# A change to a kernel

A Trainium2 kernel in Tile. Each change is traced through the code before it is run; then its result is given, and at the end why.

## The inputs

From the reference program:

~~~python
D_MODEL = 1024
BATCH = 1
SEQ = 256
DEPTH = 1
DEC_BATCH = 1
DEC_SEQ = 1024
PAST_LEN = 128
N_GROUPS = 4
D_POOL = D_MODEL
D_CONV = D_MODEL
D_FNET = D_MODEL
G_POOL = D_POOL // N_GROUPS
G_FNET = D_FNET // N_GROUPS
POOL_WINDOWS = (2, 4, 8, 16)
CONV_WIDTH = 31
CONV_PAD = CONV_WIDTH // 2
D_FF = 4 * D_MODEL
D_PLE = 256
N_BRANCH = 3
D_IN = D_POOL + 2 * D_CONV + D_FNET + N_BRANCH * D_MODEL
SPLITS = (D_POOL, D_POOL + 2 * D_CONV, D_POOL + 2 * D_CONV + D_FNET)
EPS = 1e-6
kernel_name = "hybrid_pool_conv_fourier_encoder"
_first_inputs = setup_inputs
_narrow_inputs = setup_inputs
~~~

The reference program's inputs, by name, type and shape:

~~~text
x_prompt: float32 [1, 256, 1024]
x_sample: float32 [1, 1024, 1024]
p_prompt: float32 [1, 1, 256, 256]
p_sample: float32 [1, 1, 1024, 256]
norm_mix_g: float32 [1, 1024]
w_in: float32 [1, 1024, 7168]
b_gate: float32 [1, 3072]
pool_w: float32 [1, 4, 256, 256]
pool_scale: float32 [1, 1024]
conv_w: float32 [1, 31, 1024]
conv_b: float32 [1, 1024]
conv_ln_g: float32 [1, 1024]
conv_ln_b: float32 [1, 1024]
conv_out_w: float32 [1, 1024, 1024]
fnet_w: float32 [1, 4, 256, 256]
w_o: float32 [1, 1024, 1024]
norm_ff_g: float32 [1, 1024]
w_ff1: float32 [1, 1024, 4096]
w_ff2: float32 [1, 4096, 1024]
norm_ple_g: float32 [1, 1024]
w_ple_gate: float32 [1, 1024, 1024]
w_ple_proj: float32 [1, 256, 1024]
final_norm_g: float32 [1024]
~~~

## The kernel

This version passes the check below. Parts that the changes do not touch are left out, as marked.

~~~python
from collections import deque
import numpy as np
import concourse.bass as bass
import concourse.tile as tile
from concourse import mybir
F32 = mybir.dt.float32
F32R = mybir.dt.float32r
AF = mybir.ActivationFunctionType
ALU = mybir.AluOpType
P = 128
KT = 8
S = 1024
R = 256
T = S + R
SLOT = 1288
WIDE = 1328
GAP = 15
TAPS = 31
HT = (TAPS + 1) // 2
HV = 664
HC = 648
NH = T // 2
HB = ((0, 0, 320), (512, 320, 320))
NB = ((0, 512), (512, 512), (1024, 256))
EW, OW = 642, 638
EPS = 1e-6
V_GMIX, V_GFF, V_GPLE, V_GFIN, V_BG, V_PS, V_CB, V_LG, V_LB, V_CWT = 0, 8, 16, 24, 32, 56, 64, 72, 80, 88
NV = V_CWT + KT * TAPS
NEDGE = 4 * 40
NCONST = NV + P + 10 + 1 + 4 + NEDGE
class Weights:
    def __init__(self, nc, pool, units):
        self.nc, self.pool, self.units = nc, pool, units
        self.raw, self.split = {}, {}
        self.loaded = self.prepared = self.at = 0
    def load(self, upto, parts=1):
        todo = []
        while self.loaded < min(upto, len(self.units)):
            i = self.loaded
            if self.units[i][1] is not None:
                self.raw[i] = self.pool.tile([P, 1024], F32, tag="wr", bufs=2, name=f"wr{i}")
# ... lines 42 to 50 left out
    def load_into(self, tiles):
        for t in tiles:
            self.nc.sync.dma_start(out=t[:, :1024], in_=self.units[self.loaded][1])
            self.raw[self.loaded] = t[:, :1024]
            self.loaded += 1
    def prepare_parts(self, parts):
        raw = self.raw.pop(self.prepared)
        hi, lo = self.operands()
        for c in range(0, 1024, 1024 // parts):
            cols = slice(c, c + 1024 // parts)
            self.nc.vector.tensor_copy(out=hi[:, cols], in_=raw[:, cols])
            self.nc.vector.tensor_tensor(out=lo[:, cols], in0=raw[:, cols], in1=hi[:, cols].bitcast(F32),
                                         op=ALU.subtract)
            yield
    def operands(self):
        i = self.prepared
        self.prepared += 1
        self.split[i] = tuple(self.pool.tile([P, 1024], F32R, tag=t, bufs=3, name=f"{t}{i}") for t in ("wh", "wl"))
        return self.split[i]
    def prepare(self, upto):
        nc = self.nc
        while self.prepared < min(upto, len(self.units)):
            i = self.prepared
            self.load(i + 1)
            raw = self.raw.pop(i)
            eng = self.units[i][0]
            hi, lo = self.operands()
            if eng in "dq":
                nc.vector.tensor_copy(out=hi, in_=raw)
            else:
                nc.scalar.activation(out=hi, in_=raw, func=AF.Copy)
            (nc.gpsimd if eng in "pq" else nc.vector).tensor_tensor(
                out=lo, in0=raw, in1=hi[:, :].bitcast(F32), op=ALU.subtract)
    def next(self, ahead=2, loads=3):
        i = self.at
        self.at += 1
        self.prepare(i + 1 + ahead)
        self.load(i + loads + ahead)
        return self.split.pop(i)
def trunk_tile(tc, nc, a):
    from contextlib import ExitStack
    with ExitStack() as ctx:
        _trunk(ctx, tc, nc, a)
def _trunk(ctx, tc, nc, a):
    from contextlib import ExitStack
    cp = ctx.enter_context(tc.tile_pool(name="const", bufs=1))
    wp = ctx.enter_context(tc.tile_pool(name="wts", bufs=2))
    bp = ctx.enter_context(tc.tile_pool(name="big", bufs=1))
    dp = ctx.enter_context(tc.tile_pool(name="spill", bufs=1, space=bass.MemoryType.DRAM))
    psum = {}
    def psum_pools(stack, n, **pools):
        psum.clear()
        for name, (banks, bufs) in pools.items():
            pool_ = stack.enter_context(tc.tile_pool(name=f"{name}{n}", bufs=bufs, space=bass.MemoryType.PSUM,
                                                     reuse_waits="tile"))
            psum[name] = pool_, banks
    stage_psum = ExitStack()
    psum_pools(stage_psum, 0, mm=(3, 2), sm=(1, 2))
    ctx.enter_context(tc.manual_schedule(engines={mybir.EngineType.SP}))
    dve, act, pe, pool, sp = nc.vector, nc.scalar, nc.tensor, nc.gpsimd, nc.sync
    BUFS = dict(R=16, F=8, v=2, c=2, q=2, s=3)
    count = [0]
    def slot(tag, dt=F32, name="x"):
        count[0] += 1
        cols = WIDE if tag in "vc" else SLOT
        return bp.tile([P, cols], dt, tag=tag, bufs=BUFS[tag], name=f"{name}{count[0]}")
    def spill(cols, name):
        count[0] += 1
        return dp.tile([P, cols], F32, tag=f"{name}{count[0]}", name=f"d_{name}{count[0]}")
    def psum_tile(tag):
        count[0] += 1
        pool_, banks = psum[tag]
        return pool_.tile([P, 512 * banks], F32, tag=tag, name=f"{tag}{count[0]}")
    def mm_psum():
        return psum_tile("mm")
    def sm_psum():
        return psum_tile("sm")
    def f32(ap):
        return ap.bitcast(F32)
    cst = cp.tile([P, NCONST], F32, name="cst")
    o = NV
    ident = cst[:, o:o + P]
    o += P
    mhalf = cst[:, o:o + 10]
    o += 10
    ones_col = cst[:, o:o + 1]
# ... lines 137 to 140 left out
    mean_col = cp.tile([P, 1], F32, name="mean_col")
    dve.memset(mean_col, 1.0 / 1024.0)
    def vec(base, i):
        return cst[:, base + i:base + i + 1]
    bg = deque()
    def pump(budget):
        while bg and budget > 0:
            try:
                budget -= next(bg[0])
            except StopIteration:
                bg.popleft()
    def drain():
        pump(1e9)
    def passes(ps, w, x, wc, xo, blocks, first, last, between=None, resumed=False):
        (wh, wl), (xh, xl) = w, x
        for n, (ww, xx) in enumerate(((wh, xh), (wh, xl), (wl, xh))):
            for po, xb, size in blocks:
                ins = pe.matmul(ps[:, po:po + size], ww[:, wc:wc + P], xx[:, xo + xb:xo + xb + size],
                                start=first and n == 0, stop=last and n == 2, skip_group_check=resumed)
                if between:
                    next(between, None)
        return ins
    TB = tuple((b, b, n) for b, n in NB)
    def mtile(ps, w, xs, wcs, blocks=TB, xo=0, first=True, last=True):
        for j, (x, wc) in enumerate(zip(xs, wcs)):
            passes(ps, w, x, wc, xo, blocks, first and j == 0, last and j == len(xs) - 1)
    def split(src, tag, name, cols=T, lo_tag=None, eng=dve):
        hi = slot(tag, dt=F32R, name=name + "h")
        lo = slot(lo_tag or tag, dt=F32R, name=name + "l")
        act.activation(out=hi[:, :cols], in_=src[:, :cols], func=AF.Copy)
        eng.tensor_tensor(out=lo[:, :cols], in0=src[:, :cols], in1=f32(hi[:, :cols]), op=ALU.subtract)
        return hi, lo
    def half_operand(src, tag, name, eng=dve):
        t = slot(tag, dt=F32R, name=name)
        hi, lo = t[:, :NH], t[:, NH:2 * NH]
        act.activation(out=hi, in_=src, func=AF.Copy)
        eng.tensor_tensor(out=lo, in0=src, in1=f32(hi), op=ALU.subtract)
        return hi, lo
    def by_blocks(x):
        return x.rearrange("p (b c) -> p b c", c=NH // 2)
    def half_of(ps):
        return ps[:, :1024].rearrange("p (b c) -> p b c", c=512)[:, :, :NH // 2]
    def token_rsqrt(ss, lo=0, hi=T):
        n = (hi - lo) // P
        pc = sm_psum()
        for _ in token_sums(pc, ss, lo, hi):
            pass
        return rsqrt_of(pc, n)
    def token_sums(pc, ss, lo=0, hi=T):
        for j in range((hi - lo) // P):
            pe.matmul(pc[:, j:j + 1], ss[:, lo + j * P:lo + (j + 1) * P], ones_col, start=True, stop=True)
            yield
    def rsqrt_of(pc, n):
        count[0] += 1
        c = cp.tile([P, 10], F32, tag="cmp", bufs=2, name=f"cmp{count[0]}")
        r = cp.tile([P, 10], F32, tag="cmr", bufs=2, name=f"cmr{count[0]}")
        dve.tensor_scalar(out=c[:, :n], in0=pc[:, :n], scalar1=1.0 / 1024.0, scalar2=EPS,
                          op0=ALU.mult, op1=ALU.add)
        pool.tensor_tensor(out=r[:, :n], in0=c[:, :n], in1=mhalf[:, :n], op=ALU.pow)
        return r
    def token_rows(r, dst, lo=0, hi=T, by_dma=True):
        n = (hi - lo) // P
        if by_dma:
            ps = sm_psum()
            pe.matmul(ps[:n, :P], r[:, :n], ident, start=True, stop=True)
            count[0] += 1
            rt = cp.tile([10, P], F32, tag="cmt", bufs=1, name=f"cmt{count[0]}")
            act.activation(out=rt[:n, :], in_=ps[:n, :P], func=AF.Copy)
            d = dp.tile([1, T], F32, tag=f"rt{count[0]}", name=f"d_rt{count[0]}")
            sp.dma_start(out=d[:, lo:hi].rearrange("o (j p) -> (o j) p", p=P), in_=rt[:n, :])
            sp.dma_start(out=dst[:, lo:hi], in_=d[:, lo:hi].to_broadcast([P, hi - lo]))
            return
        for j0 in range(0, n, 4):
            ps = sm_psum()
            m = min(4, n - j0)
            for j in range(m):
                pe.matmul(ps[:, j * P:(j + 1) * P], r[:, j0 + j:j0 + j + 1].to_broadcast([P, P]), ident,
                          start=True, stop=True)
            act.activation(out=dst[:, lo + j0 * P:lo + (j0 + m) * P], in_=ps[:, :m * P], func=AF.Copy)
    def token_stat(ss, dst, by_dma=True):
        token_rows(token_rsqrt(ss), dst, by_dma=by_dma)
    def stat_steps(ss, dst, k0, k1):
        r = []
        return {k0: lambda: r.append(token_rsqrt(ss)), k1: lambda: token_rows(r[0], dst)}
# ... lines 225 to 242 left out
    def row_tile(name):
        count[0] += 1
        return cp.tile([P, T], F32, tag="rb", bufs=1, name=f"{name}_{count[0]}")
    wpool = wp
    W = Weights(nc, wpool, units)
    K8 = [k * P for k in range(KT)]
    def pool_raw(b, tag):
        t = slot(tag, name="wpr")
        sp.dma_start(out=t[:, :1024], in_=a["w_pool"][b])
        return t
    PARTS = (slice(0, 512), slice(512, T)), (slice(0, T),)
# ... lines 254 to 264 left out
    F = []
    for k in range(KT):
        t = slot("F", name="xT")
        sp.dma_start(out=t[:, :T], in_=a["xT"][k])
        F.append(t)
    sp.dma_start(out=cst, in_=a["cst"])
    wpr = pool_raw(0, "s")
    W.load(4)
    rb = row_tile("rb")
    proj_d = spill(8 * T, "proj")
    ph, mw_t, mw_d, X = [], [], [], []
    ss = slot("c", name="ss")
    def square(k):
        if k == 0:
            act.activation(out=ss[:, :T], in_=F[k][:, :T], func=AF.Square)
        else:
            sq = slot("v", name="sq")
            if k == 1:
                pool.tensor_tensor(out=sq[:, :T], in0=F[k][:, :T], in1=F[k][:, :T], op=ALU.mult)
            else:
                act.activation(out=sq[:, :T], in_=F[k][:, :T], func=AF.Square)
            dve.tensor_tensor(out=ss[:, :T], in0=ss[:, :T], in1=sq[:, :T], op=ALU.add)
    def proj(ps, w, i, k, between=None):
        passes(ps, w, ph[k], k * 512 + (i % 4) * P, 0, TB, k == 0, k == 1, between)
    prj = {}
    def proj_out(i, ps):
        st = slot("R" if i < 5 else "s", name="prj")
        act.activation(out=st[:, :T], in_=ps[:, :T], func=AF.Copy)
        prj[i] = st
    def proj_spill(i):
        sp.dma_start(out=proj_d[:, i * T:(i + 1) * T], in_=prj.pop(i)[:, :T])
# ... lines 296 to 308 left out
    def channel_map_out(g, pm_, ps_):
        t = slot("cv"[g % 2], dt=F32R, name="mw")
        for src, h, l, n in ((pm_[:, :512], t[:, :512], t[:, 512:1024], 512),
                             (ps_[:4], mid[0][:4, g * 256:(g + 1) * 256], mid[1][:4, g * 256:(g + 1) * 256], 256)):
            act.activation(out=h, in_=src, func=AF.Copy)
            dve.tensor_tensor(out=l, in0=src, in1=f32(h), op=ALU.subtract)
        mw_t.append(t)
    def xn_scale(k):
        dve.scalar_tensor_tensor(out=F[k][:, :T], in0=F[k][:, :T], scalar=vec(V_GMIX, k), in1=rb,
                                 op0=ALU.mult, op1=ALU.mult)
    def pool_slots():
        return slot("R", dt=F32R, name="wph"), slot("R", dt=F32R, name="wpl")
    def pool_split(raw, hi, lo):
        dve.tensor_copy(out=hi[:, :1024], in_=raw[:, :1024])
        dve.tensor_tensor(out=lo[:, :1024], in0=raw[:, :1024], in1=f32(hi[:, :1024]), op=ALU.subtract)
# ... lines 324 to 326 left out
        ps = mm_psum()
# ... lines 328 to 351 left out
        sp.dma_start(out=pool_in[g].rearrange("p (n x) -> p n x", n=2)[:, :, cols],
                     in_=st[:, :1024].rearrange("p (n x) -> p n x", n=2))
    def map_step(g, w):
        return g, *channel_map(g, w, sm_psum(), sm_psum()[:, :256])
    xnh = []
    def xn_hi(k):
        hi = slot("R", dt=F32R, name="xnh")
        xnh.append(hi)
        return act.activation(out=hi[:, :T], in_=F[k][:, :T], func=AF.Copy)
    def xn_lo(k, eng=dve):
        lo = slot("R", dt=F32R, name="xnl")
        ins = eng.tensor_tensor(out=lo[:, :T], in0=F[k][:, :T], in1=f32(xnh[k][:, :T]), op=ALU.subtract)
        X.append((xnh[k], lo))
        return ins
    E = mybir.EngineType
    with tc.manual_schedule(engines={E.PE, E.DVE, E.Activation, E.Pool}):
# ... lines 368 to 375 left out
        for _ in steps:
# ... lines 377 to 382 left out
        pss = [mm_psum(), mm_psum()]
# ... lines 384 to 402 left out
        def proj_tile(i):
            ps = mm_psum()
            proj(ps, w, i, 0)
            proj(ps, w, i, 1)
            return ps
# ... lines 408 to 412 left out
        ps = proj_tile(4)
# ... lines 414 to 425 left out
        ps = mm_psum()
# ... lines 427 to 429 left out
        ps = mm_psum()
# ... lines 431 to 503 left out
    msp_d = dp.tile([16, 1024], F32, tag="msp", name="d_msp")
# ... lines 505 to 526 left out
    def pooled(i, u):
# ... lines 528 to 530 left out
        bufs = [slot("c", name="w1"), slot("c", name="w2")]
# ... lines 532 to 550 left out
        yield 1.8
    def pair(xs, blocks=TB, between=()):
        between = dict(between)
        ws = [W.next(), W.next(1)]
        pss = [mm_psum(), mm_psum()]
# ... lines 556 to 565 left out
    def single():
        w = W.next()
        ps = mm_psum()
        for j in range(KT):
            ins = passes(ps, w, X[j], K8[j], 0, TB, j == 0, j == KT - 1)
            if j in inside:
                with tc.issue_after(ins.ins):
                    inside.pop(j)()
        return ps
    def up_evac(i, ps):
        u = slot("v", name="up")
        for c0, c1 in ((0, 8), (1032, 1040), (1296, 1304)):
            pool.memset(u[:, c0:c1], 0.0)
        act.activation(out=u[:, 8:1032], in_=ps[:, :S], func=AF.Copy)
        act.activation(out=u[:, 1040:1296], in_=ps[:, S:T], func=AF.Copy)
        return u
    gate_d = []
    def gate(i):
        ps = single()
        st = slot("s", name="gt")
        act.activation(out=st[:, :T], in_=ps[:, :T], func=AF.Sigmoid, bias=vec(V_BG, i))
        d = spill(T, "gate")
        act.dma_start(out=d, in_=st[:, :T])
        gate_d.append(d)
    Z = []
    def zsplit(k):
        Z.append(split(F[k], "svcqFFFF"[k], "z", lo_tag="svcqFFFs"[k]))
        yield 1.4
    def fold_weights(g):
        p, m = slot("s", name="wf"), slot("s", name="wf")
        act.dma_start(out=p[:, :1024], in_=w_in[16 + 2 * g])
        act.dma_start(out=m[:, :1024], in_=w_in[17 + 2 * g])
        t = row_tile("wf")
        dve.tensor_tensor(out=t[:, :1024], in0=p[:, :1024], in1=m[:, :1024], op=ALU.add)
        yield 1.14
        dve.tensor_tensor(out=m[:, :1024], in0=p[:, :1024], in1=m[:, :1024], op=ALU.subtract)
        act.dma_start(out=folded[g], in_=t[:, :1024])
        act.dma_start(out=folded[4 + g], in_=m[:, :1024])
        yield 1.14
    fold_q = [fold(k) for k in range(KT)]
    for i, ps in enumerate(pss_u):
# ... lines 607 to 611 left out
        ps = single()
# ... lines 613 to 625 left out
    EB = ((0, 0, 322), (512, 322, 320))
    OB = ((0, 0, 320), (512, 320, 318))
    u_d = {}
    def u_evac(key, ps, blocks, cols):
# ... lines 630 to 634 left out
        if key == ("e", "sp"):
            d = dp.tile([16, EW], F32, tag="usp", name="d_usp")
# ... lines 637 to 644 left out
        ps = mm_psum()
# ... lines 646 to 650 left out
    ps = mm_psum()
# ... lines 652 to 659 left out
        ps = mm_psum()
        mtile(ps, w, Z, K8, OB, xo=EW)
        u_evac(("o", g), ps, OB, OW)
    C = [None] * 8
    lsum = []
    pair_w = cp.tile([P, KT, HT], F32, name="pair_w")
# ... lines 666 to 707 left out
    SW, waiting, free = [], deque(), []
    def swish_splits():
        while free and waiting:
            SW.append(split(C[waiting.popleft()], "R", "sw"))
            yield 1.4
    def layernorm():
        t = lsum[0]
        mu = slot("v", name="mu")
        def mean():
            for b, n in NB:
                ps = sm_psum()
                pe.matmul(ps[:, :n], mean_col.to_broadcast([P, P]), t[:, b:b + n], start=True, stop=True)
                act.activation(out=mu[:, b:b + n], in_=ps[:, :n], func=AF.Copy)
        inside[6] = mean
        yield 1e9
        ss = slot("v", name="lss")
# ... lines 724 to 734 left out
        rb = row_tile("rb")
# ... lines 736 to 774 left out
    def reload(d, tag="s", name="rl", cols=T, dt=F32):
        t = slot(tag, dt=dt, name=name)
        (pool if dt == F32R else sp).dma_start(out=t[:, :cols], in_=d)
        return t
    X = SW
    M = [None] * 8
    D = [None] * 4
    def dft_load(i, tag):
        D[i] = slot(tag, dt=F32R, name="dft")
        pool.dma_start(out=D[i], in_=a["dft"][i])
    def contribute(m, gt, product):
        if M[m] is None:
            M[m] = slot("F", name="m")
            product(M[m])
        else:
            product(gt)
            dve.tensor_tensor(out=M[m][:, :T], in0=M[m][:, :T], in1=gt[:, :T], op=ALU.add)
    def conv_out(m, ps, gt):
        contribute(m, gt, lambda d: dve.tensor_tensor(
            out=d[:, :T], in0=ps[:, :T], in1=gt[:, :T], op=ALU.mult))
    def pool_out(m, r, gt):
        contribute(m, gt, lambda d: dve.scalar_tensor_tensor(
            out=d[:, :T], in0=r[:, :T], scalar=vec(V_PS, m), in1=gt[:, :T], op0=ALU.mult, op1=ALU.mult))
    MW, UP = {}, {}
    def m_load(g):
        t = MW[g] = slot("v", dt=F32R, name="mw")
        pool.dma_start(out=t[:, :1024], in_=mw_d[g])
        pool.dma_start(out=t[:16, 1024:1280], in_=msp_d[:, g * 256:(g + 1) * 256])
    def u_load(par, g):
        UP[(par, g)] = reload(u_d[(par, g)], "c", "u" + par, 2 * (EW if par == "e" else OW), F32R)
    def usp_load():
        nonlocal usp
        usp = slot("R", dt=F32R, name="usp")
        pool.dma_start(out=usp[:16, :EW], in_=u_d[("e", "sp")])
    usp = None
    PAIRS = ((("e", 0), ("e", 128)), (("e", 256), ("e", 384)), (("e", 512), ("o", 0)),
# ... lines 811 to 833 left out
    def last_tokens(g, loc, ps):
# ... lines 835 to 845 left out
        last = loc["last"] = cp.tile([P, 8], F32, tag="last", bufs=2, name=f"last{count[0]}")
        if g == 0:
            last_evac(last, ps)
    def last_evac(last, ps):
        for ct in range(2):
            dve.tensor_tensor(
                out=last[:, 4 * ct:4 * ct + 4].rearrange("p (i s) -> p i s", i=2),
                in0=ps[:, 2 * ct:2 * ct + 2, None].to_broadcast([P, 2, 2]), in1=last_scale, op=ALU.mult)
    ungated, gated = deque(), deque()
    def gate_mult(eng):
        m, y, gt = ungated.popleft()
        eng.tensor_tensor(out=y[:, :T], in0=y[:, :T], in1=gt[:, :T], op=ALU.mult)
        gated.append((m, y))
    def gate_add():
        m, y = gated.popleft()
        dve.tensor_tensor(out=M[m][:, :T], in0=M[m][:, :T], in1=y[:, :T], op=ALU.add)
# ... lines 862 to 864 left out
        ps = mm_psum()
        def tab(i, o0, n):
            return D[i][:, o0:o0 + n], D[i + 1][:, o0:o0 + n]
        def terms(out, *ts):
            for j, (key, (hi, lo)) in enumerate(ts):
                (th, oh), (tl, ol) = loc[g][key]
                for n, (t, off, c) in enumerate(((th, oh, hi), (tl, ol, hi), (th, oh, lo))):
                    pe.matmul(out, t[:, off + ct * P:off + (ct + 1) * P], c,
                              start=j == 0 and n == 0, stop=j == len(ts) - 1 and n == 2)
# ... lines 874 to 886 left out
        be, bo = bs[:, 512 * ct:512 * ct + 256], bs[:, 512 * ct + 256:512 * ct + 512]
# ... lines 888 to 891 left out
        add = [loc[g]["last"][:, 4 * ct + n:4 * ct + n + 1] for n in range(4)]
# ... lines 893 to 908 left out
    def step_load(kind, m):
        if kind == "conv":
            return reload(gate_d[8 + m], "s", "gt")
        return reload(pooled_d[m], "vc"[m % 2], "pl"), reload(gate_d[m], "q", "gt")
# ... lines 913 to 934 left out
        ps = pss[m] if m < 2 else single()
        if m < 7:
            conv_out(m, ps, now)
    MG = [[None] * KT, [None] * KT]
    def merged_split(k, half, eng=dve):
        MG[half][k] = half_operand(M[k][:, half * NH:half * NH + NH], "R", "mg", eng)
    bs = row_tile("bs")
    with tc.manual_schedule(engines={E.PE, E.DVE, E.Activation, E.Pool}):
        for _ in first:
# ... lines 944 to 968 left out
        for _ in range(6):
# ... lines 970 to 975 left out
        for _ in range(6):
# ... lines 977 to 988 left out
    H = [None] * 8
    HALF = (slice(0, NH), slice(NH, T))
    h_d = [spill(T, "h") for _ in range(KT)]
    def half_square(ss, h, half, first):
        cols = HALF[half]
        if first:
            act.activation(out=ss[:, cols], in_=h[:, cols], func=AF.Square)
            return
        sq = slot("q", name="hsq")
        act.activation(out=sq[:, :NH], in_=h[:, cols], func=AF.Square)
        dve.tensor_tensor(out=ss[:, cols], in0=ss[:, cols], in1=sq[:, :NH], op=ALU.add)
    def residual(i, half):
        x = slot("s", name="x")
        sp.dma_start(out=x[:, :NH], in_=a["xT"][i][:, HALF[half]])
        return x
    def h_evac(i, half, ps, x):
        cols = HALF[half]
        if half == 0:
            H[i] = slot("F", name="h")
        dve.tensor_tensor(out=by_blocks(H[i][:, cols]), in0=half_of(ps), in1=by_blocks(x[:, :NH]), op=ALU.add)
        act.dma_start(out=h_d[i][:, cols], in_=H[i][:, cols])
        half_square(ss, H[i], half, i == 0)
    def normed(k, half):
        cols = HALF[half]
        dve.scalar_tensor_tensor(out=H[k][:, cols], in0=H[k][:, cols], scalar=vec(V_GFF, k), in1=rb[:, cols],
                                 op0=ALU.mult, op1=ALU.mult)
    OPS = {n: [None] * 4 for n in ("B11", "B21", "B22", "T1", "T2", "T3", "T4")}
    ss = slot("c", name="hss")
    with tc.manual_schedule(engines={E.PE}):
        for half in range(2):
            pss, ws, xs = [], [], []
            for i in range(8):
                xs.append(residual(i, half))
                if i < 2:
                    ws.append(W.next())
                    pss.append(mm_psum())
                    if i == 0:
                        continue
                    for k in range(10):
                        for n in range(2):
                            j = k - 2 * n
                            if 0 <= j < KT:
                                passes(pss[n], ws[n], MG[half][j], K8[j], 0, HB, j == 0, j == KT - 1)
                    for n in range(2):
                        h_evac(n, half, pss[n], xs[n])
                else:
                    w = W.next()
                    ps = mm_psum()
                    for j in range(KT):
                        passes(ps, w, MG[half][j], K8[j], 0, HB, j == 0, j == KT - 1)
                    h_evac(i, half, ps, xs[i])
                if half and i == 1:
                    rb = row_tile("rb")
                    r = token_rsqrt(ss, 0, NH)
                if half and i == 2:
                    token_rows(r, rb, 0, NH)
                if half and i >= 3:
                    for k in {3: (0, 4), 4: (1, 5), 5: (2, 6), 6: (3, 7)}.get(i, ()):
                        normed(k, 0)
                        OPS["B21" if k > 3 else "B11"][k % 4] = half_operand(H[k][:, HALF[0]], "R", "xn")
        stage_psum.close()
        stage_psum = ExitStack()
        psum_pools(stage_psum, 1, z=(2, 4))
        z_psum = lambda: psum_tile("z")
        t_d = {n: spill(16 * NH, n.lower()) for n in OPS}
        ring = [0]
        def weight_split(src):
            ring[0] += 1
            t = wpool.tile([P, 1024], F32R, tag=("wh", "wl")[ring[0] % 2], bufs=3, name=f"wx{ring[0]}")
            hi, lo = t[:, :512], t[:, 512:]
            act.activation(out=hi, in_=src, func=AF.Copy)
            dve.tensor_tensor(out=lo, in0=src, in1=f32(hi), op=ALU.subtract)
            return hi, lo
        def pair_raw(i):
            if i == 0:
                r = [slot("v", name="wr") for _ in range(2)]
            else:
                count[0] += 1
                r = [wpool.tile([P, 1024], F32, tag="wr", bufs=2, name=f"wr{count[0]}_{n}") for n in range(2)]
            for n in range(2):
                sp.dma_start(out=r[n][:, :1024], in_=a["w_ff1"][i + 16 * n])
            return [r[n // 2][:, (n % 2) * 512:(n % 2 + 1) * 512] for n in range(4)]
        def add(out, x, y, op=ALU.add):
            dve.tensor_tensor(out=out, in0=x, in1=y, op=op)
        def pair_weights(i):
            a11, a12, a21, a22 = pair_raw(i)
            w = {}
            def make(n):
                if n == "P1":
                    w[n] = weight_split(a11)
                elif n == "P2":
                    w[n] = weight_split(a12)
                elif n == "P5":
                    add(a21, a21, a22)
                    w[n] = weight_split(a21)
                    add(a11, a21, a11, ALU.subtract)
                    add(a21, a22, a11, ALU.subtract)
                elif n == "P6":
                    w[n] = weight_split(a11)
                elif n == "P7":
                    w[n] = weight_split(a21)
                elif n == "P3":
                    add(a12, a12, a11, ALU.subtract)
                    w[n] = weight_split(a12)
                else:
                    w[n] = weight_split(a22)
                return w[n]
            return make
        SECOND = {"P1": "B11", "P2": "B21", "P3": "B22", "P4": "T4", "P5": "T1", "P6": "T2", "P7": "T3"}
        OPEN = ("P1", "P2", "P5")
        sequence = [(int(s[1]), "P" + s[0]) for s in "10 20 11 21 50 60 51 70 61 30 71 40 31 41".split()]
        sequence += [(i, n) for i in range(2, 16) for n in ("P1", "P5", "P6", "P2", "P7", "P3", "P4")]
        makers, made = {}, deque()
        prepared = 0
        def prepare(upto):
            nonlocal prepared
            while prepared < min(upto, len(sequence)):
                i, n = sequence[prepared]
                if i not in makers:
                    makers[i] = pair_weights(i)
                made.append(makers[i](n))
                prepared += 1
        Z, S_, out_x, out_y = {}, {}, {}, {}
        def square_relu(out, x):
            dve.scalar_tensor_tensor(out=out, in0=x, scalar=0.0, in1=x, op0=ALU.max, op1=ALU.mult)
        def keep(n, i, x):
            sp.dma_start(out=t_d[n][:, i * NH:(i + 1) * NH], in_=x)
        def evacuate(i, n):
            z = Z[i, "P5" if n in ("P5", "P3") else "P2" if n == "P2" else "P1"]
            if n == "P1":
                out_x[i] = slot("s", name="hx")
                act.activation(out=by_blocks(out_x[i][:, :NH]), in_=half_of(z), func=AF.Copy)
            elif n == "P2":
                x = out_x[i][:, :NH]
                add(by_blocks(x), half_of(z), by_blocks(x))
                square_relu(x, x)
                keep("B11", i, x)
            elif n == "P5":
                out_y[i] = slot("q" if i % 2 else "s", name="hy")
                act.activation(out=by_blocks(out_y[i][:, :NH]), in_=half_of(z), func=AF.Copy)
            elif n == "P6":
                act.activation(out=by_blocks(out_x[i][:, NH:T]), in_=half_of(z), func=AF.Copy)
            elif n == "P7":
                y = out_y[i][:, :NH]
                add(by_blocks(y), half_of(z), by_blocks(y))
                square_relu(y, y)
                keep("B22", i, y)
            elif n == "P3":
                x = out_x[i][:, NH:T]
                add(by_blocks(x), half_of(z), by_blocks(x))
                square_relu(x, x)
            else:
                b11, b12, b22, b21 = (t[:, c] for t in (out_x[i], out_y[i]) for c in HALF)
                act.activation(out=by_blocks(b21), in_=half_of(z), func=AF.Relu)
                act.activation(out=b21, in_=b21, func=AF.Square)
                t = slot("F", name="ht")
                t1, t2 = t[:, :NH], t[:, NH:T]
                add(t1, b12, b11, ALU.subtract)
                keep("T1", i, t1)
                add(b12, b22, b12, ALU.subtract)
                keep("T3", i, b12)
                add(t2, b22, t1, ALU.subtract)
                keep("T2", i, t2)
                keep("B21", i, b21)
                add(b11, b21, t2, ALU.subtract)
                keep("T4", i, b11)
        def product(i, n, w, between=()):
            if n in OPEN:
                Z[i, n] = z_psum()
            z = Z[i, "P5" if n in ("P5", "P3") else "P2" if n == "P2" else "P1"]
            for k in range(4):
                passes(z, w, OPS[SECOND[n]][k], k * P, 0, HB, n in OPEN and k == 0, k == 3, resumed=n not in OPEN)
                if k in between:
                    between[k]()
            evacuate(i, n)
        def second_sums():
            nonlocal stat_ps, r
            stat_ps = z_psum()
            for _ in token_sums(stat_ps, ss, NH, T):
                pass
            r = rsqrt_of(stat_ps, 5)
        def second_rows():
            for j in range(5):
                c = 512 + j * P if j < 4 else P
                pe.matmul(stat_ps[:, c:c + P], r[:, j:j + 1].to_broadcast([P, P]), ident, start=True, stop=True)
            act.activation(out=rb[:, NH:NH + 512], in_=stat_ps[:, 512:1024], func=AF.Copy)
            act.activation(out=rb[:, NH + 512:T], in_=stat_ps[:, P:2 * P], func=AF.Copy)
            q = [(H[k][:, :NH], H[k][:, NH:T], H[k + 4][:, :NH], H[k + 4][:, NH:T]) for k in range(4)]
            for k in range(4):
                normed(k, 1)
                b11, b12, b21, b22 = q[k]
                add(b11, b12, b11, ALU.subtract)
                OPS["T1"][k] = half_operand(b11, "R", "xn")
            for k in range(4):
                normed(k + 4, 1)
                b11, b12, b21, b22 = q[k]
                add(b11, b22, b11, ALU.subtract)
                OPS["T2"][k] = half_operand(b11, "R", "xn")
            for k in range(4):
                b11, b12, b21, b22 = q[k]
                add(b12, b22, b12, ALU.subtract)
                OPS["T3"][k] = half_operand(b12, "v" if k < 2 else "c", "xn")
                add(b21, b21, b11, ALU.subtract)
            for k in range(4):
                OPS["B22"][k] = half_operand(q[k][3], "F", "xn")
            for k in range(4):
                OPS["T4"][k] = half_operand(q[k][2], "F" if k else "q", "xn")
        stat_ps = None
        AHEAD = 5
        for at, (i, n) in enumerate(sequence):
            prepare(at + 1 + AHEAD)
            hooks = {0: {3: second_sums}, 1: {2: second_rows}}.get(at, {})
            product(i, n, made.popleft(), hooks)
        SUMS = (("P1", "B11", 0, 0), ("P6", "T2", 0, 1), ("P7", "T3", 1, 1), ("P4", "T4", 1, 0),
                ("P2", "B21", 0, 0), ("P5", "T1", 1, 1), ("P3", "B22", 0, 1))
        S2, S3 = {}, {}
        steps2 = [(p, tp) for p in range(7) for tp in range(8)]
        def block(i, j, tp, t=None):
            if t is None:
                count[0] += 1
                t = wpool.tile([P, 1024], F32, tag="wr", bufs=2, name=f"wr{count[0]}")
            sp.dma_start(out=t, in_=a["w_ff2"][(i * 2 + j) * 8 + tp])
            return t
        raws2, ops2 = deque(), deque()
        def load2(n):
            p, tp = steps2[n]
            name, second = SUMS[p][:2]
            raw = {}
            raw["t"] = slot("s", name="tr")
            sp.dma_start(out=raw["t"][:, :T], in_=t_d[second][:, tp * T:(tp + 1) * T])
            if name == "P1":
                raw["a"] = block(0, 0, tp)
                S3[tp] = block(1, 0, tp, slot("R", name="s3")[:, :1024])
            elif name != "P7":
                raw["a"] = block(*{"P6": (1, 1), "P4": (1, 1), "P2": (0, 1), "P5": (0, 0), "P3": (0, 1)}[name], tp)
            raws2.append(raw)
        def prepare2(n):
            p, tp = steps2[n]
            name = SUMS[p][0]
            raw = raws2.popleft()
            x = [half_operand(raw["t"][:, c], "vc"[n % 2], "tx") for c in HALF]
            w = raw.get("a")
            if name == "P1":
                add(S3[tp], w, S3[tp], ALU.subtract)
            elif name == "P6":
                t = S2[tp] = slot("R", name="s2")[:, :1024]
                add(t, w, S3[tp], ALU.subtract)
                w = t
            elif name == "P7":
                w = S3.pop(tp)
            elif name == "P5":
                add(w, S2[tp], w)
            elif name == "P3":
                add(w, w, S2.pop(tp), ALU.subtract)
            count[0] += 1
            hi, lo = (wpool.tile([P, 1024], F32R, tag=t, bufs=3, name=f"{t}f{count[0]}") for t in ("wh", "wl"))
            act.activation(out=hi, in_=w, func=AF.Copy)
            dve.tensor_tensor(out=lo, in0=w, in1=f32(hi), op=ALU.subtract)
            ops2.append((x, (hi, lo)))
        loaded2 = prepared2 = 0
        ss = row_tile("hss")
        XP = [[None] * KT, [None] * KT]
        def scaled_half(k, half):
            t = slot("R", dt=F32R, name="hp")
            hi, lo = t[:, :NH], t[:, NH:T]
            h, g = H[k][:, HALF[half]], vec(V_GPLE, k)
            act.activation(out=hi, in_=h, func=AF.Copy, scale=g)
            dve.scalar_tensor_tensor(out=lo, in0=h, scalar=g, in1=f32(hi), op0=ALU.mult, op1=ALU.subtract)
            XP[half][k] = hi, lo
        for n, (p, tp) in enumerate(steps2):
            name, _, oh, th = SUMS[p]
            while loaded2 < min(n + 3, len(steps2)):
                load2(loaded2)
                loaded2 += 1
            while prepared2 < min(n + 2, len(steps2)):
                prepare2(prepared2)
                prepared2 += 1
            if p == 0 and 1 < tp < 6:
                for k in (2 * tp - 4, 2 * tp - 3):
                    H[k] = slot("F", name="h")
                    sp.dma_start(out=H[k][:, :T], in_=h_d[k])
            x, w = ops2.popleft()
            if tp == 0 and name in OPEN:
                Z = [z_psum() for _ in range(4)]
            for m in range(4):
                for t in range(2):
                    passes(Z[m], w, x[t], t * 512 + m * P, 0, HB, tp == 0 and t == 0 and name in OPEN,
                           tp == 7 and t == 1, resumed=name not in OPEN)
                if tp == 7:
                    h = by_blocks(H[4 * oh + m][:, HALF[th]])
                    add(h, half_of(Z[m]), h)
                    if name in ("P2", "P5", "P3"):
                        half_square(ss, H[4 * oh + m], th, m == 0 and name != "P3")
            if p == 4 and tp == 7:
                for k in range(4, KT):
                    half_square(ss, H[k], 0, False)
            if p == 5 and tp < 4:
                scaled_half(tp, 0)
                scaled_half(4 + tp, 0)
            if p == 6 and tp < 4:
                scaled_half(4 + tp, 1)
        for k in range(4):
            scaled_half(k, 1)
        stage_psum.close()
    psum_pools(ctx, 2, mm=(3, 2), sm=(1, 2))
    units = [("q", a["w_gate"][i]) for i in (0, 1, 2, 3, 4, 5, 6, 7, 0, 1)]
    W = Weights(nc, wpool, units + [("p", a["w_gate"][i]) for i in range(2, 7)])
# ... lines 1296 to 1298 left out
    def gate_product(ps, w, blocks):
        for k in range(KT):
            for n, (wn, xn) in enumerate(((0, 0), (0, 1), (1, 0))):
                for po, half, xo, size in blocks:
                    pe.matmul(ps[:, po:po + size], w[wn][:, K8[k]:K8[k] + P], XP[half][k][xn][:, xo:xo + size],
                              start=k == 0 and n == 0, stop=k == KT - 1 and n == 2)
    def first_gate(i, ps, pj, blocks, lo, hi):
        t = slot("s", name="pg")
        for po, half, xo, m in blocks:
# ... lines 1308 to 1327 left out
    rb = row_tile("rb")
    started = set()
    A_, B_ = ((0, 0, 0, 320), (512, 0, 320, 320)), ((1024, 1, 0, S - NH),)
# ... lines 1331 to 1340 left out
        ps = mm_psum()
# ... lines 1342 to 1355 left out
    with tc.manual_schedule(engines={E.PE, E.DVE, E.Activation, E.Pool}):
# ... lines 1357 to 1361 left out
        pss = {}
        def quarter(t, n):
            return t[:, (n % 4) * R:(n % 4 + 1) * R]
        def gate_a(n):
            t = quarter(tk, n)
            dve.tensor_tensor(out=t, in0=pss[n][:, :R], in1=rb2[:, S:T], op=ALU.mult)
            act.activation(out=t, in_=t, func=AF.Sigmoid)
        def gate_b(n):
            i = order[n]
            t = quarter(tk, n)
            h = H[i][:, S:T]
            dve.tensor_tensor(out=t, in0=t, in1=quarter(pj2[i // 4], i), op=ALU.mult)
            dve.tensor_tensor(out=h, in0=h, in1=t, op=ALU.add)
        def gate_c(n, eng, between=lambda: None):
            i = order[n]
            h = H[i][:, S:T]
            sq = wk[:, (1 + n % 4) * R:(2 + n % 4) * R] if n else fs2
            act.activation(out=sq, in_=h, func=AF.Square)
            between()
            if n:
                eng.tensor_tensor(out=fs2, in0=fs2, in1=sq, op=ALU.add)
            act.activation(out=quarter(hy[i // 4], i), in_=h, func=AF.Copy, scale=vec(V_GFIN, i))
        def out_first(i, eng):
            y = H[i][:, :S]
            if eng is dve:
                dve.scalar_tensor_tensor(out=y, in0=y, scalar=vec(V_GFIN, i), in1=rb[:, :S],
                                         op0=ALU.mult, op1=ALU.mult)
            else:
                eng.tensor_tensor(out=y, in0=y, in1=rb[:, :S], op=ALU.mult)
            sp.dma_start(out=a["yT"][i][:, :S], in_=y)
# ... lines 1392 to 1434 left out
        token_rows(r, rb, S, T, by_dma=False)
# ... lines 1436 to 1439 left out
def _round12(x):
    m, e = np.frexp(x.astype(np.float32).astype(np.float64))
    return np.ldexp(np.round(m * 4096.0) / 4096.0, e).astype(np.float32)
# ... lines 1443 to 1446 left out
    def put(i, o, v):
        t[i, :, o:o + v.shape[1]] = v
# ... lines 1449 to 1484 left out
        def factor(size, t):
            cnt = min(t + h - 1, size - 1) - max(t - h, 0) + 1
            return win / cnt
# ... lines 1488 to 1495 left out
    def unit(w, m):
        return w.reshape(KT, P, m, P).transpose(2, 1, 0, 3).reshape(m, P, KT * P)
# ... lines 1498 to 1521 left out
    def cols_of(v, n):
        return v.reshape(n, P).T
# ... lines 1524 to 1533 left out
def kernel(**inputs):
    import concourse.bacc as bacc
    from concourse.bass_utils import run_bass_kernel_spmd
    arrays = _layout({k: np.asarray(v) for k, v in inputs.items()})
    nc = bacc.Bacc("TRN2", target_bir_lowering=False, num_devices=1)
    aps = {k: nc.dram_tensor(f"in_{k}", v.shape, F32, kind="ExternalInput").ap() for k, v in arrays.items()}
    aps["yT"] = nc.dram_tensor("out_yT", (KT, P, T), F32, kind="ExternalOutput").ap()
    with tile.TileContext(nc) as tc:
        trunk_tile(tc, nc, aps)
    res = run_bass_kernel_spmd(nc, [{f"in_{k}": v for k, v in arrays.items()}], core_ids=[0])
    y = res.results[0]["out_yT"].reshape(1024, T)
    return (np.ascontiguousarray(y[:, S:].T).reshape(1, R, 1024), np.ascontiguousarray(y[:, :S].T).reshape(1, S, 1024))
~~~

## The check

Each version is built for the chip and then run in the instruction-level simulator with its race detector on. The run must end, and the outputs must be finite and agree with the reference within bounds. A version can fail by a data race, a semaphore race, a deadlock, NaN or inf, wrong values, a read of memory that it has not written, or a refusal by the build. The simulator fills memory that was never written with NaN and refuses most reads of bytes that still belong to an earlier tile. Tile gives a tile its slot at its first write; tiles of one tag take their slots in the order in which the code first writes them, while other ready work may be reordered; a deadlock over slots is found when the kernel is built.

## Change 1, to the kernel above

~~~diff
--- before.py
+++ after.py
@@ -124,7 +124,7 @@
     def mm_psum():
         return psum_tile("mm")
     def sm_psum():
-        return psum_tile("sm")
+        return psum_tile("sm" if "sm" in psum else "z")
     def f32(ap):
         return ap.bitcast(F32)
     cst = cp.tile([P, NCONST], F32, name="cst")
@@ -1013,43 +1013,32 @@
         dve.scalar_tensor_tensor(out=H[k][:, cols], in0=H[k][:, cols], scalar=vec(V_GFF, k), in1=rb[:, cols],
                                  op0=ALU.mult, op1=ALU.mult)
     OPS = {n: [None] * 4 for n in ("B11", "B21", "B22", "T1", "T2", "T3", "T4")}
+    stage_psum.close()
+    stage_psum = ExitStack()
+    psum_pools(stage_psum, 1, z=(2, 4))
+    z_psum = lambda: psum_tile("z")
     ss = slot("c", name="hss")
+    def out_tile(i, half, x, w):
+        ps = z_psum()
+        for j in range(KT):
+            passes(ps, w, MG[half][j], K8[j], 0, HB, j == 0, j == KT - 1)
+        h_evac(i, half, ps, x)
     with tc.manual_schedule(engines={E.PE}):
-        for half in range(2):
-            pss, ws, xs = [], [], []
-            for i in range(8):
-                xs.append(residual(i, half))
-                if i < 2:
-                    ws.append(W.next())
-                    pss.append(mm_psum())
-                    if i == 0:
-                        continue
-                    for k in range(10):
-                        for n in range(2):
-                            j = k - 2 * n
-                            if 0 <= j < KT:
-                                passes(pss[n], ws[n], MG[half][j], K8[j], 0, HB, j == 0, j == KT - 1)
-                    for n in range(2):
-                        h_evac(n, half, pss[n], xs[n])
-                else:
-                    w = W.next()
-                    ps = mm_psum()
-                    for j in range(KT):
-                        passes(ps, w, MG[half][j], K8[j], 0, HB, j == 0, j == KT - 1)
-                    h_evac(i, half, ps, xs[i])
-                if half and i == 1:
-                    rb = row_tile("rb")
-                    r = token_rsqrt(ss, 0, NH)
-                if half and i == 2:
-                    token_rows(r, rb, 0, NH)
-                if half and i >= 3:
-                    for k in {3: (0, 4), 4: (1, 5), 5: (2, 6), 6: (3, 7)}.get(i, ()):
-                        normed(k, 0)
-                        OPS["B21" if k > 3 else "B11"][k % 4] = half_operand(H[k][:, HALF[0]], "R", "xn")
-        stage_psum.close()
-        stage_psum = ExitStack()
-        psum_pools(stage_psum, 1, z=(2, 4))
-        z_psum = lambda: psum_tile("z")
+        xs = [residual(i, 0) for i in range(3)]
+        ws = [W.next(2 - i) for i in range(3)]
+        pss = [z_psum() for _ in range(3)]
+        for k in range(KT + 4):
+            for n in range(3):
+                j = k - 2 * n
+                if 0 <= j < KT:
+                    passes(pss[n], ws[n], MG[0][j], K8[j], 0, HB, j == 0, j == KT - 1)
+            if k - 7 in (0, 2, 4):
+                n = (k - 7) // 2
+                h_evac(n, 0, pss[n], xs[n])
+        for i in range(3, KT):
+            x = residual(i, 0)
+            out_tile(i, 0, x, W.next())
+    with tc.manual_schedule(engines={E.PE, E.DVE, E.Activation, E.Pool}):
         t_d = {n: spill(16 * NH, n.lower()) for n in OPS}
         ring = [0]
         def weight_split(src):
@@ -1096,7 +1085,7 @@
             return make
         SECOND = {"P1": "B11", "P2": "B21", "P3": "B22", "P4": "T4", "P5": "T1", "P6": "T2", "P7": "T3"}
         OPEN = ("P1", "P2", "P5")
-        sequence = [(int(s[1]), "P" + s[0]) for s in "10 20 11 21 50 60 51 70 61 30 71 40 31 41".split()]
+        sequence = [(int(s[1]), "P" + s[0]) for s in "10 20 11 21 50 51 60 61 70 71 30 31 40 41".split()]
         sequence += [(i, n) for i in range(2, 16) for n in ("P1", "P5", "P6", "P2", "P7", "P3", "P4")]
         makers, made = {}, deque()
         prepared = 0
@@ -1160,45 +1149,6 @@
                 passes(z, w, OPS[SECOND[n]][k], k * P, 0, HB, n in OPEN and k == 0, k == 3, resumed=n not in OPEN)
                 if k in between:
                     between[k]()
-            evacuate(i, n)
-        def second_sums():
-            nonlocal stat_ps, r
-            stat_ps = z_psum()
-            for _ in token_sums(stat_ps, ss, NH, T):
-                pass
-            r = rsqrt_of(stat_ps, 5)
-        def second_rows():
-            for j in range(5):
-                c = 512 + j * P if j < 4 else P
-                pe.matmul(stat_ps[:, c:c + P], r[:, j:j + 1].to_broadcast([P, P]), ident, start=True, stop=True)
-            act.activation(out=rb[:, NH:NH + 512], in_=stat_ps[:, 512:1024], func=AF.Copy)
-            act.activation(out=rb[:, NH + 512:T], in_=stat_ps[:, P:2 * P], func=AF.Copy)
-            q = [(H[k][:, :NH], H[k][:, NH:T], H[k + 4][:, :NH], H[k + 4][:, NH:T]) for k in range(4)]
-            for k in range(4):
-                normed(k, 1)
-                b11, b12, b21, b22 = q[k]
-                add(b11, b12, b11, ALU.subtract)
-                OPS["T1"][k] = half_operand(b11, "R", "xn")
-            for k in range(4):
-                normed(k + 4, 1)
-                b11, b12, b21, b22 = q[k]
-                add(b11, b22, b11, ALU.subtract)
-                OPS["T2"][k] = half_operand(b11, "R", "xn")
-            for k in range(4):
-                b11, b12, b21, b22 = q[k]
-                add(b12, b22, b12, ALU.subtract)
-                OPS["T3"][k] = half_operand(b12, "v" if k < 2 else "c", "xn")
-                add(b21, b21, b11, ALU.subtract)
-            for k in range(4):
-                OPS["B22"][k] = half_operand(q[k][3], "F", "xn")
-            for k in range(4):
-                OPS["T4"][k] = half_operand(q[k][2], "F" if k else "q", "xn")
-        stat_ps = None
-        AHEAD = 5
-        for at, (i, n) in enumerate(sequence):
-            prepare(at + 1 + AHEAD)
-            hooks = {0: {3: second_sums}, 1: {2: second_rows}}.get(at, {})
-            product(i, n, made.popleft(), hooks)
         SUMS = (("P1", "B11", 0, 0), ("P6", "T2", 0, 1), ("P7", "T3", 1, 1), ("P4", "T4", 1, 0),
                 ("P2", "B21", 0, 0), ("P5", "T1", 1, 1), ("P3", "B22", 0, 1))
         S2, S3 = {}, {}
@@ -1246,6 +1196,89 @@
             dve.tensor_tensor(out=lo, in0=w, in1=f32(hi), op=ALU.subtract)
             ops2.append((x, (hi, lo)))
         loaded2 = prepared2 = 0
+        def ahead2(loads, preparations):
+            nonlocal loaded2, prepared2
+            while loaded2 < min(loads, len(steps2)):
+                load2(loaded2)
+                loaded2 += 1
+            while prepared2 < min(preparations, len(steps2)):
+                prepare2(prepared2)
+                prepared2 += 1
+        def second_scale(k):
+            h = H[k][:, HALF[1]]
+            act.activation(out=h, in_=h, func=AF.Copy, scale=vec(V_GFF, k))
+        for i in range(KT):
+            x = residual(i, 1)
+            out_tile(i, 1, x, W.next())
+            if i == 0:
+                rb = row_tile("rb")
+                r = token_rsqrt(ss, 0, NH)
+            if i == 1:
+                token_rows(r, rb, 0, NH)
+            for k in {2: (0, 4), 3: (1, 5), 4: (2, 6), 5: (3, 7)}.get(i, ()):
+                normed(k, 0)
+                OPS["B21" if k > 3 else "B11"][k % 4] = half_operand(H[k][:, HALF[0]], "R", "xn")
+            if 4 < i < 7:
+                prepare(2 * i - 8)
+            if 4 < i:
+                second_scale(i - 1)
+        prepare(6)
+        stat_ps = z_psum()
+        def second_sums():
+            nonlocal r
+            for _ in token_sums(stat_ps, ss, NH, T):
+                pass
+            r = rsqrt_of(stat_ps, 5)
+        def second_rows():
+            for j in range(5):
+                c = 512 + j * P if j < 4 else P
+                pe.matmul(stat_ps[:, c:c + P], r[:, j:j + 1].to_broadcast([P, P]), ident, start=True, stop=True)
+            act.activation(out=rb[:, NH:NH + 512], in_=stat_ps[:, 512:1024], func=AF.Copy)
+            act.activation(out=rb[:, NH + 512:T], in_=stat_ps[:, P:2 * P], func=AF.Copy)
+            for k in range(4, KT):
+                h = H[k][:, HALF[1]]
+                pool.tensor_tensor(out=h, in0=h, in1=rb[:, HALF[1]], op=ALU.mult)
+        def operand(name, k):
+            b11, b12, b21, b22 = (h[:, c] for h in (H[k], H[k + 4]) for c in HALF)
+            if name == "T1":
+                normed(k, 1)
+                add(b11, b12, b11, ALU.subtract)
+                OPS[name][k] = half_operand(b11, "R", "xn")
+            elif name == "T2":
+                add(b11, b22, b11, ALU.subtract)
+                OPS[name][k] = half_operand(b11, "R", "xn")
+            elif name == "T3":
+                add(b12, b22, b12, ALU.subtract)
+                OPS[name][k] = half_operand(b12, "v" if k < 2 else "c", "xn")
+            elif name == "B22":
+                OPS[name][k] = half_operand(b22, "F", "xn")
+            else:
+                add(b21, b21, b11, ALU.subtract)
+                OPS[name][k] = half_operand(b21, "F" if k else "q", "xn")
+        behind = {0: (evacuate, 6), 1: ("T1 0", "T1 1", evacuate, "T1 2"), 2: (evacuate, "T1 3"),
+                  3: (evacuate, 8, "T2 0", "T2 1", "T2 2", "T2 3"), 4: (evacuate, 9),
+                  5: (evacuate, 10, "T3 0", "T3 1", "T3 2", "T3 3"),
+                  6: (evacuate, 11, "B22 0", "B22 1", "B22 2", "B22 3"),
+                  7: (evacuate, 12, "T4 0", "T4 1", "T4 2", "T4 3")}
+        for at, (i, n) in enumerate(sequence):
+            product(i, n, made.popleft(), {0: {3: second_sums}, 1: {2: second_rows}}.get(at, {}))
+            left = len(sequence) - at
+            if left == 5:
+                ahead2(2, 0)
+            if left == 1:
+                ahead2(3, 2)
+            for step in behind.get(at, (evacuate, at + 6)):
+                if step is evacuate:
+                    evacuate(i, n)
+                elif isinstance(step, int):
+                    prepare(step)
+                else:
+                    name, k = step.split()
+                    operand(name, int(k))
+            if at == 0:
+                second_scale(7)
+            if left == 2:
+                ahead2(3, 1)
         ss = row_tile("hss")
         XP = [[None] * KT, [None] * KT]
         def scaled_half(k, half):
@@ -1257,16 +1290,11 @@
             XP[half][k] = hi, lo
         for n, (p, tp) in enumerate(steps2):
             name, _, oh, th = SUMS[p]
-            while loaded2 < min(n + 3, len(steps2)):
-                load2(loaded2)
-                loaded2 += 1
-            while prepared2 < min(n + 2, len(steps2)):
-                prepare2(prepared2)
-                prepared2 += 1
-            if p == 0 and 1 < tp < 6:
-                for k in (2 * tp - 4, 2 * tp - 3):
-                    H[k] = slot("F", name="h")
-                    sp.dma_start(out=H[k][:, :T], in_=h_d[k])
+            ahead2(n + 3, n + 2)
+            if p < 2 and 1 < tp < 6:
+                k = 4 * p + tp - 2
+                H[k] = slot("F", name="h")
+                sp.dma_start(out=H[k][:, :T], in_=h_d[k])
             x, w = ops2.popleft()
             if tp == 0 and name in OPEN:
                 Z = [z_psum() for _ in range(4)]
~~~

### Trace

1. Hunks in order.
 - `sm_psum` falls back to tag `z`.
 - The PSUM switch to `z=(2, 4)` moves ahead of the output projection. Half 0 becomes a three-tile wavefront, and the rest goes through `out_tile`.
 - A new `manual_schedule` block covers PE, DVE, Activation and Pool. It holds ff1, half 1 and all of ff2.
 - `sequence` is reordered to `10 20 11 21 50 51 60 61 70 71 30 31 40 41`.
 - `product` no longer evacuates. The operand building leaves `second_rows` and moves into `operand` and the table `behind`. Tags touched include R, F, v, c, q, s, wr, wh, wl and z.
 - `ahead2` replaces the ff2 loops, and H reloads spread over `p < 2`.

2. PSUM. Is 2 banks × 4 bufs within 8 banks, with the old pools gone? `stage_psum.close()` runs before `psum_pools(stage_psum, 1, z=(2, 4))`, so the total is 8 banks.
 - The wavefront has `k` from 0 to 11. Tile n finishes j = 7 at k = 7, 9 and 11, and `k - 7 in (0, 2, 4)` evacuates at exactly those steps. Three tiles are live out of four slots.
 - In the sequence, Z[0,P1] is written first and `stat_ps` second (hook at k == 3). Z[0,P2] and Z[1,P1] follow, and then Z[1,P2] takes `stat_ps`'s slot.
 - Z[0,P5] takes Z[0,P2]'s slot and Z[1,P5] takes Z[1,P2]'s. At most four are live, each released by an earlier `evacuate` or by the copies in `second_rows`. This closes.
 - The fallback tile is 1024 columns wide, and `token_rows` uses `ps[:n, :P]`, which fits.

3. Weight tiles wh and wl, 3 each. `W.next(2 - i)` for i = 0, 1, 2 asks `prepare` for i0+3 each time, so three pairs are live.
 - In half 1, trip i = 5 has u5, u6 and u7 live. `prepare(2)` after its `out_tile` takes u5's wl and wh, `prepare(4)` takes u6's and `prepare(6)` takes u7's.
 - `ring` starts at wl, so index 0 is wl, 1 is wh, and index n reuses the slot of n−6.
 - `behind[3]` prepares to 8: indices 6 and 7 reuse 0 and 1, whose products are issued. The default `at + 6` makes index at+5 reuse at−1. This closes.

4. Pair order. For i = 0 the order is P1 P2 P5 P6 P7 P3 P4, as before, so the in-place updates of a11, a12 and a21 come in the same order. The values are right.

5. Tag v (2 slots) under the new manual order. `pair_raw(0)` takes both: `r = [slot("v", name="wr") for _ in range(2)]`. r[0] holds a11 and a12; r[1] holds a21 and a22.
 - Who reads them last? The P3 branch has `add(a12, a12, a11, ALU.subtract)` and then `weight_split(a12)`. The P4 branch has `weight_split(a22)`.
 - Indices: 0:0P1, 1:0P2, 2:1P1, 3:1P2, 4:0P5, 5:1P5, 6:0P6, 7:1P6, 8:0P7, 9:1P7, 10:0P3, 11:1P3, 12:0P4, 13:1P4.
 - Index 10 is prepared by `6: (evacuate, 11, ...)`. Index 12 is prepared by the default at at = 8, which asks for 14.
 - The next v tiles come at `5: (evacuate, 10, "T3 0", ...)`: `half_operand(b12, "v" if k < 2 else "c", "xn")`. At that point only indices up to 9 are prepared, so r[0] still has its index-10 readers ahead.
 - T3 0's first write is `act.activation(out=hi, ...)` on ACT, which is now kept in program order. It needs a v slot, and r[0] is freed only by index 10's `weight_split`, itself an `act.activation` later on ACT. ACT would wait for itself.

6. Could that close some other way?
 - The older block held only `engines={E.PE}`, so ACT and DVE could run index 10 before T3. The new block names `E.DVE, E.Activation`.
 - Could a reuse wait finer than the whole tile avoid it? `hi` covers columns 0–639 and index 10 reads 0–1023 of r[0], so the bytes overlap anyway.
 - Could another v tile be the one freed? `BUFS` gives `v=2` and both are r[0] and r[1]; r[1] frees later still, at index 12. Nothing in the printed lines breaks the cycle.

7. Tag F (8 slots). All eight are `H[0..7]` when ff1 begins.
 - `6: (..., "B22 0", ...)` does `half_operand(b22, "F", "xn")`, which needs a free F slot.
 - H[0..3] are still read by the T4 branch, `add(b21, b21, b11, ALU.subtract)`, where b11 is a half of H[k]. That now runs at at = 7. In the removed `second_rows` the same subtraction stood in the T3 loop, ahead of the B22 loop.
 - H[4..7] are also read there through b21. So no F tile has its last access issued before B22 0's first write.
 - ACT stops at that write. T4 0's DVE add comes after B22 0's own DVE `tensor_tensor` for `lo`, which needs that same slot. This is a second cycle of the same kind, independent of step 5.

8. Remaining tags, briefly.
 - R: B11 and B21 take the eight slots of MG half 0. T1 and T2 take those of MG half 1, whose products are earlier. Closed.
 - c: `ss` ends at `second_sums` (at = 0), and T3 2 and 3 come at at = 5. The printed code shows no other holder.
 - q: `hsq` tiles end with half 1, before `hy` of i = 1.
 - s: out_x[0], out_x[1] and out_y[0] make three.
 - wr: pair 2 loads at at = 9, after index 13 was prepared at at = 8. Closed.

9. Scaling values. `second_scale` multiplies H's second half by V_GFF for k = 4..7, and `second_rows` then multiplies by rb on Pool, in SBUF, which is legal there. For k < 4, `normed(k, 1)` does both. `half_square` reads h before the scaling on ACT's program order, and the h_d store is an earlier ACT-issued DMA read that Tile's tracking orders. Values would be right if the run got that far.

10. Lines of `load`, `pair`, `u_evac` and others left out do not decide steps 5 and 7, whose writers and readers are all printed. Both are slot cycles on engines held to program order, certain on every schedule. The v cycle (T3 0, at = 5) is met first and the F cycle (B22 0, at = 6) next. No earlier fault was found. The forecast is a deadlock over slots, found while the kernel is built.

Verdict before the run: it deadlocks (chance of passing: 4 in 100).

### Result

The version deadlocked.

~~~text
DeadlockException: Deadlock detected!
Tile xn636_9015 (needed by I-9016, InstActivation from kernel.py::176) is waiting for a slot of tag 'v' of pool 'big' (bufs=2); all of that tag's slots are held by wr607_8633, wr608_8634.
If the tiles on a line above must be live at the same time, raise bufs= for their tag or give some of them another tag.
  line 1569, in kernel: with tile.TileContext(nc) as tc:
~~~

## Trying a fix

Step 5 found this fault: `xn636_9015` is T3 0's `hi`, written by `half_operand`'s activation, and `wr607_8633` and `wr608_8634` are r[0] and r[1], holding both `v` slots. Step 7's F cycle, which this message does not show, is mended too.

~~~diff
--- before.py
+++ after.py
@@ -1251,13 +1251,13 @@
                 add(b12, b22, b12, ALU.subtract)
                 OPS[name][k] = half_operand(b12, "v" if k < 2 else "c", "xn")
+                add(b21, b21, b11, ALU.subtract)
             elif name == "B22":
                 OPS[name][k] = half_operand(b22, "F", "xn")
             else:
-                add(b21, b21, b11, ALU.subtract)
                 OPS[name][k] = half_operand(b21, "F" if k else "q", "xn")
         behind = {0: (evacuate, 6), 1: ("T1 0", "T1 1", evacuate, "T1 2"), 2: (evacuate, "T1 3"),
                   3: (evacuate, 8, "T2 0", "T2 1", "T2 2", "T2 3"), 4: (evacuate, 9),
-                  5: (evacuate, 10, "T3 0", "T3 1", "T3 2", "T3 3"),
-                  6: (evacuate, 11, "B22 0", "B22 1", "B22 2", "B22 3"),
+                  5: (evacuate, 10),
+                  6: (evacuate, 13, "T3 0", "T3 1", "T3 2", "T3 3", "B22 0", "B22 1", "B22 2", "B22 3"),
                   7: (evacuate, 12, "T4 0", "T4 1", "T4 2", "T4 3")}
         for at, (i, n) in enumerate(sequence):
~~~

After product 6, `prepare(13)` splits indices 10 and 12, so both `v` slots are free before T3 0 and T3 1. Index 12 reuses index 6's weight slot, whose product is already issued. T3 still precedes product 8. Moving the subtraction into T3 frees H[0] to H[3] for B22, and the T4 tiles follow into H[4] to H[6]. The remaining risk is a further cycle on in-order engines, perhaps in left-out code or at the join with ff2. Chance of passing: 80 in 100.

The patched version passed the check.

The run confirms that the build orders every slot and that the values agree; the patched version was not run on a chip. It cures the `v` cycle and keeps the block that names PE, DVE, Activation and Pool, the new sequence and the wavefront. It gives up building T3 behind product 5, so T3 and B22 share the step behind product 6. No run tested the moved subtraction alone, so the F cycle is not proven by a run.

## Why change 1 failed

A tile can take a slot only after the last access of the tile that held it. That access must not itself wait for the new tile's first write, whether through its data or through the program order of an engine, and the chain may run over several engines. The rule comes from slot allocation together with `manual_schedule`. Before the change, this part stood in a block that named only `E.PE`, so the ACT and DVE splits could be ordered ahead of T3. The same rule covers tag F.

On a chip. The build stops while the instructions are being ordered, so no program exists and nothing reaches a chip.

The trace in hindsight. Step 5 decided it and its counts hold, and step 6 rightly names the engine list as what removed the reordering. Step 7 follows from the printed code, but the `v` cycle stopped the build first, and the patched version mends both at once. Its pass bears out step 8 on tag `c`, which leaned on printed code alone, and step 9 on the values.

To carry over. When engines are put under a manual schedule, list for each slot tag the last accesses of the tile whose slot the next tile needs, and check that none of them waits for the next tile's first write, directly or through data and program order on any engine.
